# MLP half of the block: hand-over from the up projection's block sums to the two-pass Winograd down projection

A Trainium2 kernel in Tile, reviewed for correctness before it was run.

## The reference

~~~python
import math
import jax, jax.numpy as jnp
from jax import lax
import numpy as np
D_MODEL = 1024
BATCH = 1
SEQ = 1024
DEPTH = 1
DN_HEADS = 8
DN_HEAD_DIM = 128
DN_W = DN_HEADS * DN_HEAD_DIM
DN_CONV = 4
DN_CHUNK = 64
NSA_HEADS = 16
NSA_GROUPS = 4
NSA_REP = NSA_HEADS // NSA_GROUPS
NSA_HEAD_DIM = 64
NSA_W = NSA_HEADS * NSA_HEAD_DIM
NSA_KV_W = NSA_GROUPS * NSA_HEAD_DIM
CMP_LEN = 32
CMP_STRIDE = 16
CMP_HIDDEN = 2 * NSA_HEAD_DIM
SLC_LEN = 64
SLC_TOPK = 8
WINDOW = 256
ATT_QBLK = 128
SLC_QBLK = 64
D_FF = 4 * D_MODEL
IN_WIDTH = 4 * DN_W + 2 * DN_HEADS + NSA_W + 6 * NSA_KV_W + 3 * NSA_HEADS + 2 * D_MODEL
EPS = 1e-6
NEG = -1e30
FORCE = 1e9
kernel_name = "hybrid_gdn_nsa_parallel_block"
def _in_split_points():
    sizes = [3 * DN_W, DN_W, DN_HEADS, DN_HEADS,
             NSA_W, NSA_KV_W, NSA_KV_W, NSA_KV_W, NSA_KV_W, NSA_KV_W, NSA_KV_W, 3 * NSA_HEADS,
             D_MODEL, D_MODEL]
    return [int(v) for v in np.cumsum(sizes)[:-1]]
def rmsnorm(x, gain):
    xf = x.astype(jnp.float32)
    y = xf * lax.rsqrt(jnp.mean(xf * xf, axis=-1, keepdims=True) + EPS)
    return (y * gain.astype(jnp.float32)).astype(x.dtype)
def l2norm(x):
    xf = x.astype(jnp.float32)
    return (xf * lax.rsqrt(jnp.sum(xf * xf, axis=-1, keepdims=True) + EPS)).astype(x.dtype)
def alibi_slopes(n_heads):
    return jnp.asarray(2.0 ** (-8.0 * np.arange(1, n_heads + 1) / n_heads), jnp.float32)
def causal_depthwise_conv(x, w):
    k, c = w.shape
    return lax.conv_general_dilated(x, w[:, None, :].astype(x.dtype), window_strides=(1,),
                                    padding=[(k - 1, 0)], dimension_numbers=('NWC', 'WIO', 'NWC'),
                                    feature_group_count=c)
def chunk_gated_delta_rule(q, k, v, g, beta):
    B, S, H, dk = q.shape
    dv = v.shape[-1]
    C = DN_CHUNK
    N = S // C
    f32 = jnp.float32
    def chunks(t):
        t = t.astype(f32).reshape((B, N, C, H) + t.shape[3:])
        return jnp.moveaxis(t, (1, 3), (0, 2))
    q = chunks(q) * (dk ** -0.5)
    k = chunks(k)
    v = chunks(v)
    beta = chunks(beta)
    gc = jnp.cumsum(chunks(g), axis=-1)
    kb = k * beta[..., None]
    vb = v * beta[..., None]
    causal = jnp.tril(jnp.ones((C, C), bool))
    strict = jnp.tril(jnp.ones((C, C), bool), -1)
    decay = jnp.exp(jnp.where(causal, gc[..., :, None] - gc[..., None, :], -jnp.inf))
    a = jnp.where(strict, jnp.einsum('nbhid,nbhjd->nbhij', kb, k) * decay, 0.0)
    t_mat = a + jnp.eye(C, dtype=f32)
    u = lax.linalg.triangular_solve(t_mat, vb, left_side=True, lower=True)
    w = lax.linalg.triangular_solve(t_mat, kb * jnp.exp(gc)[..., None], left_side=True, lower=True)
    qk = jnp.einsum('nbhid,nbhjd->nbhij', q, k) * decay
    q_dec = q * jnp.exp(gc)[..., None]
    k_end = k * jnp.exp(gc[..., -1:] - gc)[..., None]
    g_last = jnp.exp(gc[..., -1])
    def step(state, inp):
        qd, ke, u_c, w_c, qk_c, gl = inp
        v_new = u_c - jnp.einsum('bhcd,bhde->bhce', w_c, state)
        o = jnp.einsum('bhcd,bhde->bhce', qd, state) + jnp.einsum('bhij,bhje->bhie', qk_c, v_new)
        state = state * gl[..., None, None] + jnp.einsum('bhcd,bhce->bhde', ke, v_new)
        return state, o
    s0 = jnp.zeros((B, H, dk, dv), f32)
    _, o = lax.scan(step, s0, (q_dec, k_end, u, w, qk, g_last))
    return jnp.moveaxis(o, (0, 2), (1, 3)).reshape(B, S, H, dv)
def gated_deltanet(qkv, z, b_logit, a_logit, conv_w, a_log, dt_bias, out_norm):
    B, S, _ = qkv.shape
    f32 = jnp.float32
    qkv = jax.nn.silu(causal_depthwise_conv(qkv, conv_w))
    q, k, v = jnp.split(qkv, 3, axis=-1)
    q = l2norm(q.reshape(B, S, DN_HEADS, DN_HEAD_DIM))
    k = l2norm(k.reshape(B, S, DN_HEADS, DN_HEAD_DIM))
    v = v.reshape(B, S, DN_HEADS, DN_HEAD_DIM)
    beta = jax.nn.sigmoid(b_logit.astype(f32))
    g = -jnp.exp(a_log.astype(f32)) * jax.nn.softplus(a_logit.astype(f32) + dt_bias.astype(f32))
    o = chunk_gated_delta_rule(q, k, v, g, beta)
    o = rmsnorm(o, out_norm) * jax.nn.silu(z.reshape(B, S, DN_HEADS, DN_HEAD_DIM).astype(f32))
    return o.reshape(B, S, DN_W).astype(qkv.dtype)
def cmp_to_slc_overlap(n_cmp, n_sel):
    c0 = np.arange(n_cmp)[:, None] * CMP_STRIDE
    j0 = np.arange(n_sel)[None, :] * SLC_LEN
    ov = np.clip(np.minimum(c0 + CMP_LEN, j0 + SLC_LEN) - np.maximum(c0, j0), 0, None) / CMP_LEN
    return jnp.asarray(ov, jnp.float32)
def compress_blocks(t, pos_emb, w1, w2, idx):
    B, _, G, d = t.shape
    n_cmp = idx.shape[0]
    blk = t[:, idx] + pos_emb[:, None, :].astype(t.dtype)
    blk = jnp.moveaxis(blk, 3, 2).reshape(B, n_cmp, G, CMP_LEN * d)
    return jax.nn.gelu(blk @ w1) @ w2
def window_branch(q, k, v, slopes):
    B, S, G, R, _ = q.shape
    span = WINDOW + ATT_QBLK
    kp = jnp.pad(k, ((0, 0), (WINDOW, 0), (0, 0), (0, 0)))
    vp = jnp.pad(v, ((0, 0), (WINDOW, 0), (0, 0), (0, 0)))
    def block(i):
        t0 = i * ATT_QBLK
        qb = lax.dynamic_slice_in_dim(q, t0, ATT_QBLK, axis=1)
        kb = lax.dynamic_slice_in_dim(kp, t0, span, axis=1)
        vb = lax.dynamic_slice_in_dim(vp, t0, span, axis=1)
        qpos = t0 + jnp.arange(ATT_QBLK)
        kpos = t0 - WINDOW + jnp.arange(span)
        dist = qpos[:, None] - kpos[None, :]
        mask = (dist >= 0) & (dist < WINDOW) & (kpos[None, :] >= 0)
        s = jnp.einsum('bqgrd,bkgd->bgrqk', qb, kb).astype(jnp.float32) - slopes[:, :, None, None] * dist
        p = jax.nn.softmax(jnp.where(mask, s, NEG), axis=-1).astype(vb.dtype)
        return jnp.einsum('bgrqk,bkge->bqgre', p, vb)
    o = lax.map(block, jnp.arange(S // ATT_QBLK))
    return jnp.moveaxis(o, 0, 1).reshape(B, S, G, R, -1)
def selection_branch(q, k, v, sel_idx, slopes):
    B, S, G, R, dk = q.shape
    dv = v.shape[-1]
    n_sel = S // SLC_LEN
    K = sel_idx.shape[-1]
    kblk = jnp.moveaxis(k.reshape(B, n_sel, SLC_LEN, G, dk), 3, 1).reshape(B, G, n_sel, SLC_LEN * dk)
    vblk = jnp.moveaxis(v.reshape(B, n_sel, SLC_LEN, G, dv), 3, 1).reshape(B, G, n_sel, SLC_LEN * dv)
    gather = jax.vmap(jax.vmap(lambda tab, ix: tab[ix]))
    def block(i):
        t0 = i * SLC_QBLK
        qb = lax.dynamic_slice_in_dim(q, t0, SLC_QBLK, axis=1)
        ib = lax.dynamic_slice_in_dim(sel_idx, t0, SLC_QBLK, axis=2)
        flat = ib.reshape(B, G, SLC_QBLK * K)
        kg = gather(kblk, flat).reshape(B, G, SLC_QBLK, K * SLC_LEN, dk)
        vg = gather(vblk, flat).reshape(B, G, SLC_QBLK, K * SLC_LEN, dv)
        kpos = (ib[..., None] * SLC_LEN + jnp.arange(SLC_LEN)).reshape(B, G, SLC_QBLK, K * SLC_LEN)
        qpos = t0 + jnp.arange(SLC_QBLK)
        dist = (qpos[:, None] - kpos)[:, :, None]
        s = jnp.einsum('bqgrd,bgqkd->bgrqk', qb, kg).astype(jnp.float32) - slopes[None, :, :, None, None] * dist
        p = jax.nn.softmax(jnp.where(dist >= 0, s, NEG), axis=-1).astype(vg.dtype)
        return jnp.einsum('bgrqk,bgqke->bqgre', p, vg)
    o = lax.map(block, jnp.arange(S // SLC_QBLK))
    return jnp.moveaxis(o, 0, 1).reshape(B, S, G, R, dv)
def nsa_mixer(q, k_c, v_c, k_s, v_s, k_w, v_w, gate_logits, q_norm, kn_cmp, kn_slc, kn_win,
              cmp_pos_k, cmp_w1_k, cmp_w2_k, cmp_pos_v, cmp_w1_v, cmp_w2_v):
    B, S, _ = q.shape
    G, R, d = NSA_GROUPS, NSA_REP, NSA_HEAD_DIM
    f32 = jnp.float32
    slopes = alibi_slopes(NSA_HEADS).reshape(G, R)
    pos = jnp.arange(S)
    q = (rmsnorm(q.reshape(B, S, NSA_HEADS, d), q_norm) * (d ** -0.5)).reshape(B, S, G, R, d)
    kv = lambda t: t.reshape(B, S, G, d)
    n_cmp = (S - CMP_LEN) // CMP_STRIDE + 1
    idx = np.arange(n_cmp)[:, None] * CMP_STRIDE + np.arange(CMP_LEN)[None, :]
    kc = rmsnorm(compress_blocks(kv(k_c), cmp_pos_k, cmp_w1_k, cmp_w2_k, idx), kn_cmp)
    vc = compress_blocks(kv(v_c), cmp_pos_v, cmp_w1_v, cmp_w2_v, idx)
    cmp_end = jnp.asarray(idx[:, -1])
    dist_c = pos[:, None] - cmp_end[None, :]
    s_c = jnp.einsum('bsgrd,bcgd->bgrsc', q, kc).astype(f32) - slopes[:, :, None, None] * dist_c
    any_valid = (pos >= CMP_LEN - 1).astype(f32)[:, None]
    p_c = jax.nn.softmax(jnp.where(dist_c >= 0, s_c, NEG), axis=-1) * any_valid
    o_cmp = jnp.einsum('bgrsc,bcgd->bsgrd', p_c.astype(vc.dtype), vc)
    n_sel = S // SLC_LEN
    imp = jnp.einsum('bgrsc,cj->bgsj', p_c, cmp_to_slc_overlap(n_cmp, n_sel))
    j = jnp.arange(n_sel)[None, :]
    blk_t = (pos // SLC_LEN)[:, None]
    imp = jnp.where(j <= blk_t, imp, NEG)
    imp = jnp.where((j == blk_t) | (j == 0), FORCE, imp)
    _, sel_idx = lax.top_k(imp, min(SLC_TOPK, n_sel))
    o_slc = selection_branch(q, rmsnorm(kv(k_s), kn_slc), kv(v_s), sel_idx, slopes)
    o_win = window_branch(q, rmsnorm(kv(k_w), kn_win), kv(v_w), slopes)
    gates = jax.nn.sigmoid(gate_logits.astype(f32)).reshape(B, S, G, R, 3)
    o = gates[..., 0:1] * o_cmp + gates[..., 1:2] * o_slc + gates[..., 2:3] * o_win
    return o.reshape(B, S, NSA_W).astype(q.dtype)
def setup_inputs(seed: int = 0) -> dict:
    key = jax.random.key(seed)
    ks = jax.random.split(key, 24)
    f32 = jnp.float32
    L = DEPTH
    def nrm(k, shape, scale):
        return jax.random.normal(k, shape, f32) * scale
    def gain(k, n):
        return 1.0 + 0.02 * jax.random.normal(k, (L, n), f32)
    dt = jnp.exp(jax.random.uniform(ks[4], (L, DN_HEADS), f32, math.log(1e-3), math.log(1e-1)))
    flat = CMP_LEN * NSA_HEAD_DIM
    return {
        "x": nrm(ks[0], (BATCH, SEQ, D_MODEL), 1.0),
        "norm_mix": gain(ks[1], D_MODEL),
        "w_in": nrm(ks[2], (L, D_MODEL, IN_WIDTH), D_MODEL ** -0.5),
        "dn_conv": nrm(ks[3], (L, DN_CONV, 3 * DN_W), DN_CONV ** -0.5),
        "dn_a_log": jnp.log(jax.random.uniform(ks[5], (L, DN_HEADS), f32, 1.0, 16.0)),
        "dn_dt_bias": dt + jnp.log(-jnp.expm1(-dt)),
        "dn_out_norm": gain(ks[6], DN_HEAD_DIM),
        "nsa_q_norm": gain(ks[7], NSA_HEAD_DIM),
        "nsa_k_norm_cmp": gain(ks[8], NSA_HEAD_DIM),
        "nsa_k_norm_slc": gain(ks[9], NSA_HEAD_DIM),
        "nsa_k_norm_win": gain(ks[10], NSA_HEAD_DIM),
        "cmp_pos_k": nrm(ks[11], (L, CMP_LEN, NSA_HEAD_DIM), 0.1),
        "cmp_w1_k": nrm(ks[12], (L, flat, CMP_HIDDEN), flat ** -0.5),
        "cmp_w2_k": nrm(ks[13], (L, CMP_HIDDEN, NSA_HEAD_DIM), CMP_HIDDEN ** -0.5),
        "cmp_pos_v": nrm(ks[14], (L, CMP_LEN, NSA_HEAD_DIM), 0.1),
        "cmp_w1_v": nrm(ks[15], (L, flat, CMP_HIDDEN), flat ** -0.5),
        "cmp_w2_v": nrm(ks[16], (L, CMP_HIDDEN, NSA_HEAD_DIM), CMP_HIDDEN ** -0.5),
        "w_proj_dn": nrm(ks[17], (L, DN_W, D_MODEL), DN_W ** -0.5),
        "w_proj_nsa": nrm(ks[18], (L, NSA_W, D_MODEL), NSA_W ** -0.5),
        "w_out": nrm(ks[19], (L, D_MODEL, D_MODEL), D_MODEL ** -0.5),
        "norm_mlp": gain(ks[20], D_MODEL),
        "w_up": nrm(ks[21], (L, D_MODEL, D_FF), D_MODEL ** -0.5),
        "w_down": nrm(ks[22], (L, D_FF, D_MODEL), D_FF ** -0.5),
    }
def reference(x, norm_mix, w_in, dn_conv, dn_a_log, dn_dt_bias, dn_out_norm,
              nsa_q_norm, nsa_k_norm_cmp, nsa_k_norm_slc, nsa_k_norm_win,
              cmp_pos_k, cmp_w1_k, cmp_w2_k, cmp_pos_v, cmp_w1_v, cmp_w2_v,
              w_proj_dn, w_proj_nsa, w_out, norm_mlp, w_up, w_down):
    splits = _in_split_points()
    for l in range(DEPTH):
        h = rmsnorm(x, norm_mix[l])
        (dn_qkv, dn_z, dn_b, dn_a, ns_q, ns_kc, ns_vc, ns_ks, ns_vs, ns_kw, ns_vw, ns_gate,
         gate_dn, gate_nsa) = jnp.split(h @ w_in[l], splits, axis=-1)
        o_dn = gated_deltanet(dn_qkv, dn_z, dn_b, dn_a, dn_conv[l], dn_a_log[l], dn_dt_bias[l], dn_out_norm[l])
        o_ns = nsa_mixer(ns_q, ns_kc, ns_vc, ns_ks, ns_vs, ns_kw, ns_vw, ns_gate,
                         nsa_q_norm[l], nsa_k_norm_cmp[l], nsa_k_norm_slc[l], nsa_k_norm_win[l],
                         cmp_pos_k[l], cmp_w1_k[l], cmp_w2_k[l], cmp_pos_v[l], cmp_w1_v[l], cmp_w2_v[l])
        mix = jax.nn.sigmoid(gate_dn) * (o_dn @ w_proj_dn[l]) + jax.nn.sigmoid(gate_nsa) * (o_ns @ w_proj_nsa[l])
        x = x + mix @ w_out[l]
        h2 = rmsnorm(x, norm_mlp[l])
        x = x + jnp.square(jax.nn.relu(h2 @ w_up[l])) @ w_down[l]
    return x
_drawn_inputs = setup_inputs
def setup_inputs(seed=0):
    import zlib
    import numpy as np
    out = dict(_drawn_inputs(seed))
    spreads = {}
    factors = {'norm_mix': 4.202,
     'dn_out_norm': 8.0,
     'nsa_q_norm': 8.0,
     'nsa_k_norm_cmp': 107.304,
     'nsa_k_norm_slc': 24.492,
     'nsa_k_norm_win': 25.612,
     'cmp_pos_k': 8.0,
     'cmp_pos_v': 26.704,
     'norm_mlp': 12.792}
    for name, (base, spread) in spreads.items():
        noise = np.random.default_rng([zlib.crc32(name.encode()), seed]).standard_normal(out[name].shape)
        drawn = base * np.exp(spread * noise) if base else spread * noise
        out[name] = __import__('jax').numpy.asarray(drawn.astype(out[name].dtype))
    for name, factor in factors.items():
        out[name] = (out[name] * factor).astype(out[name].dtype)
    return out
~~~

## The kernel before

This version produced NaN or inf:

~~~text
NonfiniteError: acd_143 has 65536 nan elements, 100%
~~~

Parts that the change does not touch are left out, as marked.

~~~python
from contextlib import ExitStack
from types import SimpleNamespace
import numpy as np
import concourse.bass as bass
import concourse.tile as tile
from concourse import mybir
from concourse._compat import with_exitstack
F32 = mybir.dt.float32
F32R = mybir.dt.float32r
BF16 = mybir.dt.bfloat16
AF = mybir.ActivationFunctionType
OP = mybir.AluOpType
AX = mybir.AxisListType
PSUM = bass.MemoryType.PSUM
DRAM = bass.MemoryType.DRAM
S = 1024
D = 1024
NT = 8
NDN = 8
NG = 4
NCMP = 63
DFF = 4096
EPS = 1e-6
BIG = 1e35
FLT_MIN = 1.17549435e-38
ASTR = 128 * 128 + 128
CH = 64
WB = 5
CONST = (("ident", "tri", "blk", "ones", "anyv"), ("m1", "m2", "l1", "l2"),
# ... lines 30 to 94 left out
def prep(I):
    f = np.float32
    I = {k: np.asarray(v, dtype=f) for k, v in I.items()}
# ... lines 98 to 127 left out
def body(ctx: ExitStack, tc: tile.TileContext, A, out):
    nc = tc.nc
    V, SC, GP, PE, SY = nc.vector, nc.scalar, nc.gpsimd, nc.tensor, nc.sync
    _, AT, _, _ = constants()
    PL, stacks = SimpleNamespace(), {}
    def pool(n, bufs=1, side="left", **kw):
        stacks[n] = ExitStack()
        setattr(PL, n, stacks[n].enter_context(tc.tile_pool(name=n, bufs=bufs, side=side, **kw)))
    def bank(n, bufs):
        pool(n, bufs, space=PSUM)
    def shut(*names):
        for n in names:
            stacks.pop(n).close()
    cp = ctx.enter_context(tc.tile_pool(name="consts", bufs=1))
    wp = ctx.enter_context(tc.tile_pool(name="wp", bufs=1))
    pool("cq")
    dr = ctx.enter_context(tc.tile_pool(name="scratch", bufs=1, space=DRAM))
# ... lines 145 to 163 left out
    def load_consts(pool, i):
        n = f"cst{i}"
        cst[i] = pool.tile([128, A[n].shape[1]], F32, name=n, bufs=1)
# ... lines 167 to 178 left out
    sm_raw = PL.pa.tile([128, 8, 64], F32, name="smr")
    SY.dma_start(sm_raw, A["w_sm"])
    cols = cp.tile([128, A["cols"].shape[1]], F32, name="cols")
    SY.dma_start(cols, A["cols"])
    for half in range(2):
        for k in range(8):
            xs.append(PL.pa.tile([128, 512], F32, name=f"x{half}{k}"))
            SY.dma_start(xs[-1], A["x"][k, :, half * 512:(half + 1) * 512])
        if half == 0:
            load_consts(cp, 0)
            cp_raw = [wp.tile([128, 4, 128], F32, name="wr", bufs=3) for _ in range(2)]
# ... lines 190 to 192 left out
    rows = cp.tile([128, A["rows"].shape[1]], F32, name="rows")
    SY.dma_start(rows, A["rows"][0].partition_broadcast(128))
    mhalf = cp.tile([128, 64], F32, name="mhalf")
# ... lines 196 to 200 left out
    def root_rows(sa, ps, tag, sb, r4, rd=None):
        p = ps.tile([128, 512], F32, name=tag)
# ... lines 203 to 205 left out
        d = sb.tile([128, 512], F32, name="rd" if rd is None else "tmp", bufs=rd or 1)
# ... lines 207 to 209 left out
        p = ps.tile([128, 512], F32, name=tag)
        mm(p, K("ones"), flat(d), True, True)
        return p
    gcd = dr.tile([8, 1024], F32, name="gcd")
    ond = dr.tile([8, 128, 1024], F32, name="ond")
    odd = dr.tile([8, 128, 1024], F32, name="odd")
    mxd = dr.tile([8, 128, 1024], F32, name="mxd")
    gtd = dr.tile([16, 128, 1024], F32, name="gtd")
    nsd = dr.tile([16, 128, 1024], F32, name="nsd")
    x1d = dr.tile([8, 128, 1024], F32, name="x1d")
    acd = dr.tile([16, 7, 128, 512], F32, name="acd")
    nvd = dr.tile([2, 1024, 256], F32, name="nvd")
    asc = [dr.tile([NT, ASTR], F32, name=f"asc{i}") for i in range(2)]
    xzs = [dr.tile([2, NT, ASTR], F32, name=f"xzs{i}") for i in range(2)]
    def parts(wr, w=128):
        wh = wp.tile([128, 4, w], F32R, name="wh", bufs=WB)
        wl = wp.tile([128, 4, w], F32R, name="wl", bufs=WB)
# ... lines 227 to 229 left out
    def unit(src):
        ks = []
        for i in range(2):
            wr = wp.tile([128, 4, 128], F32, name="wr", bufs=3)
# ... lines 234 to 236 left out
    hh = PL.hp.tile([128, 8, S], F32R, name="hh")
    hl = PL.hp.tile([128, 8, S], F32R, name="hl")
# ... lines 239 to 241 left out
    HALF = [slice(0, 512), slice(512, 1024)]
    turn_g = [0]
    def gtile(w=512):
        turn_g[0] += 1
        if turn_g[0] % 2:
            return PL.gb.tile([128, w], F32, name="g") if hasattr(PL, "gb") else PL.pT.tile([128, w], F32, name="T")
        return PL.ga.tile([128, w], F32, name="g")
# ... lines 249 to 254 left out
    rows_r = PL.hp.tile([128, 2, 512], F32, name="rr")
    col_r = PL.hp.tile([128, 8], F32, name="cr")
# ... lines 257 to 261 left out
    def x_sums(half):
        sa = [PL.pa.tile([128, 512], F32, name=f"sa{i}") for i in range(2)]
        for k in range(8):
# ... lines 265 to 267 left out
            sq = PL.pa.tile([128, 512], F32, name="sq", bufs=4)
# ... lines 269 to 287 left out
    CX = {}
    exT = PL.pb.tile([64, S], F32, name="exT")
    CX["x", 0] = PL.pb.tile([128, 2 * S], F32, name="cx")
# ... lines 291 to 303 left out
    p_sm, p_cp = [PL.pc.tile([128, 512], F32, name="c") for _ in range(2)]
# ... lines 305 to 310 left out
    gq = PL.cq.tile([128, 2, NT, NG, 8], F32, name="gq")
    gates = PL.cq.tile([128, NT, 48], F32, name="gates")
    gc = PL.cq.tile([128, 8, NT], F32, name="gc")
    eg = PL.cq.tile([128, 8, NT], F32, name="eg")
    ek = PL.cq.tile([128, 8, NT], F32, name="ek")
    beta = PL.cq.tile([128, 8, NT], F32, name="beta")
    hbeta = PL.cq.tile([128, 8, NT], F32, name="hbeta")
    beg = PL.cq.tile([128, 8, NT], F32, name="beg")
    def gating():
        pb = PL.pb
        ext = PL.pt.tile([128, NT, 64], F32, name="tp")
# ... lines 322 to 327 left out
        for qb in range(4):
            sl = pb.tile([128, 4, 32], F32, name="sl", bufs=2)
            V.tensor_copy(sl, ident[:, 32 * qb:32 * qb + 32].unsqueeze(1).to_broadcast([128, 4, 32]))
            pg = PL.ps.tile([128, NT, 4, 4, 3], F32, name="s")
# ... lines 332 to 338 left out
        th = pb.tile([128, 8, NT], F32, name="th")
# ... lines 340 to 342 left out
        xa = pb.tile([128, 8, NT], F32, name="xa")
        V.tensor_tensor(xa, ext[:, :, 8:16].rearrange("p t h -> p h t"),
                        rows[:, 8:16].unsqueeze(2).to_broadcast([128, 8, NT]), OP.add)
        e = pb.tile([128, 8, NT], F32, name="e")
        V.scalar_tensor_tensor(e, xa, -1.0, xa, op0=OP.mult, op1=OP.max)
        act(e, e, AF.Exp, scale=-1.0)
        na = pb.tile([128, 8], F32, name="na")
        act(na, rows[:, 0:8], AF.Exp)
        V.tensor_scalar(na, na, -1.0, None, op0=OP.mult)
        s1 = pb.tile([128, 8, NT], F32, name="s1")
# ... lines 353 to 355 left out
        s2 = pb.tile([128, 8, NT], F32, name="th")
        V.tensor_tensor(s2, s1, s1, OP.mult)
        ln = pb.tile([128, 8, NT], F32, name="ln")
# ... lines 359 to 365 left out
        pg = PL.pc.tile([128, 64], F32, name="c")
        mm(pg, K("tri"), ln.rearrange("p h t -> p (h t)"), True, True)
        act(gc, pg.rearrange("p (h t) -> p h t", t=NT))
        pg = PL.pc.tile([128, 64], F32, name="c")
# ... lines 370 to 374 left out
        pg = PL.pc.tile([64, 128], F32, name="c")
        PE.transpose(pg, gc.rearrange("p h t -> p (h t)"), ident)
        gct = pb.tile([64, 128], F32, name="gct")
        act(gct, pg)
        SY.dma_start(gcd.rearrange("h (t k) -> (h t) k", k=128), gct)
    kcb = PL.cq.tile([128, NG, 128], F32, name="kcb")
    vcb = PL.cq.tile([128, NG, 128], F32, name="vcb")
    def cp_prep(u):
        CX["w", u] = unit(A["w_cp"][u])
    def cp_rows(u, half):
        if half == 0:
            CX["x", u] = PL.pb.tile([128, 2 * S], F32, name="cx")
# ... lines 387 to 389 left out
    def cmp_load(v):
        pos = PL.pb.tile([128, 16], F32, name="pos", bufs=2)
        SY.dma_start(pos, A["cpos"][v])
        CX["pos", v] = pos
        CX["w2", v] = PL.pb.tile([128, 64], F32, name="w2", bufs=2)
        SY.dma_start(CX["w2", v], A["cw2"][v])
    def cmp_hidden(u, i):
        v = u // 2
        x = CX["x", u]
        w1 = wp.tile([128, 4, 128], F32, name="wr", bufs=3)
        SY.dma_start(w1, A["cw1"][v, i])
        if i == 0:
            CX["h", u] = PL.ps.tile([128, 2, NCMP], F32, name="s")
# ... lines 403 to 407 left out
        if u % 2 == 0:
            if i == 0:
                CX["pb", v] = PL.pb.tile([128, 4, 128], F32, name="pb")
            p = CX["pb", v]
            t_ = PL.pb.tile([128, 4, 128], F32, name="pt")
# ... lines 413 to 416 left out
    def cmp_act(u):
        pb = PL.pb
        bp = PL.pc.tile([128, 1], F32, name="c")
        for j in range(4):
            mm(bp, CX["pb", u][:, j, :], K("ones")[:, 0:1], j == 0, j == 3)
        bias = pb.tile([128, 1], F32, name="bias", bufs=2)
        V.tensor_copy(bias, bp)
        a = pb.tile([128, 2, 2, NCMP], F32, name="ga", bufs=1)
        for i in range(2):
            act(a[:, i], CX["h", 2 * u + i], AF.Identity, bias=bias)
        b = pb.tile([128, 2, 2, NCMP], F32, name="gb", bufs=1)
# ... lines 428 to 435 left out
    def cmp_out(u):
        pb = PL.pb
        pc = PL.pc.tile([128, 4, 64], F32, name="c")
# ... lines 439 to 446 left out
        kr = pb.tile([64, 4, 64], F32, name="ga")
        act(kr[:NCMP], pc[:NCMP], AF.Copy, scale=0.5)
        sq = pb.tile([64, 4, 64], F32, name="gb")
        V.tensor_tensor(sq[:NCMP], kr[:NCMP], kr[:NCMP], OP.mult)
        ss = pb.tile([64, 4], F32, name="kss")
        V.tensor_reduce(ss[:NCMP], sq[:NCMP], axis=AX.X, op=OP.add)
        rk = pb.tile([64, 4], F32, name="krk")
# ... lines 454 to 456 left out
        kcs = pb.tile([64, NG, 2, 64], F32, name="pt")
# ... lines 458 to 460 left out
    def cmp_keys():
        pt = PL.pc.tile([128, 4, 64], F32, name="c")
# ... lines 463 to 487 left out
    zer = pd.tile([128, 1024], F32, name="gcB", bufs=1)
# ... lines 489 to 493 left out
    og = pd.tile([128, 1], F32, name="og", bufs=1)
    V.tensor_scalar(og, cols[:, 16:17], 0.5, None, op0=OP.mult)
    qcol = pd.tile([128, 1], F32, name="qcol", bufs=1)
# ... lines 497 to 501 left out
    def t4(name, bufs, n=128):
        return pd.tile([128, 4, n], F32, name=name, bufs=bufs)
    def t2(name, bufs):
        return PL.p2.tile([128, 4, 128], F32, name=name, bufs=bufs)
    zs = [pd.tile([128, 4, 128], F32, name=f"zs{i}", bufs=1) for i in range(2)]
# ... lines 507 to 510 left out
    qks = [pd.tile([128, 6, 64], F32, name=f"qk{i}", bufs=1) for i in range(3)]
# ... lines 512 to 514 left out
    def flip(src, pool="pt", name="tp"):
        pt = getattr(PL, pool).tile([128, 4, 128], F32, name=name)
# ... lines 517 to 519 left out
    def four(l, r):
        p = PL.ps.tile([128, 4, r.shape[2]], F32, name="s")
# ... lines 522 to 524 left out
    def each(l, r):
        p = PL.ps.tile([128, 4, 64], F32, name="s")
# ... lines 527 to 530 left out
    def pairs(l, r):
        p = PL.ps.tile([128, 4, 64], F32, name="s")
# ... lines 533 to 545 left out
    def head(h, s0):
        H = {}
        a_, xz = asc[h % 2], xzs[h % 2]
        S4 = [slice(0, 4), slice(4, 8)]
        def decay_rows():
            H["gcB"] = gcB = pd.tile([128, S], F32, name="gcB", bufs=1)
# ... lines 552 to 554 left out
        def conv(s, half):
# ... lines 556 to 558 left out
            xp = pd.tile([128, 515], F32, name="xp", bufs=2)
# ... lines 560 to 575 left out
        def k_natural(half):
            sl = S4[half]
            ps = flip(H.pop(("ac", 1, half)))
            sq = t4("tmp", 1)
            act(sq, ps, AF.Square)
            ss = pd.tile([128, 4], F32, name="ss", bufs=4)
# ... lines 582 to 621 left out
        def blocks():
            ab = pd.tile([64, 16, 16], F32, name="ab", bufs=1)
            SY.dma_start(ab, diag(a_))
            xi = pd.tile([64, 2, 16, 16], F32, name="xi", bufs=1)
            X = xi[:, 0]
            V.memset(X, 0.0)
            V.memset(X.rearrange("p a b -> p (a b)")[:, 0:256:17], 1.0)
            xt = pd.tile([64, 64], F32, name="xt", bufs=1)
# ... lines 630 to 642 left out
        def row_decay():
            gcB = H["gcB"]
            H["gl"] = gl = pd.tile([128, 16], F32, name="gl", bufs=2)
            act(gl, gcB[:, CH - 1::CH], AF.Exp)
            act(gcB, gcB, AF.Exp)
        def q_sums(half):
            sq = t4("tmp", 1)
            act(sq, H["ac", 0, half], AF.Square)
            ps = PL.pt.tile([128, 4], F32, name="tp")
# ... lines 652 to 654 left out
            rq = pd.tile([128, 4], F32, name="rq", bufs=4)
# ... lines 656 to 658 left out
        def k_q(half):
            ac = H.pop(("ac", 0, half))
            dt = H["qk", half][:, 1:5]
            V.tensor_tensor(dt, dt, pairs(H["kT", half], ac), OP.mult)
            w = pd.tile([128, 4, 256], F32, name="wq", bufs=2)
# ... lines 664 to 666 left out
        def v_natural(half):
            ps = flip(H.pop(("ac", 2, half)))
            v_ = t4("vb", 2)
            V.tensor_tensor(v_, ps, b3(hbeta[:, h, S4[half]]), OP.mult)
# ... lines 671 to 693 left out
        def u_w(half):
            z, vb = zs[half], H["vb", half]
            u = t2("u", 2)
            p = PL.ps.tile([128, 4, 128], F32, name="s")
# ... lines 698 to 706 left out
        def chunk(c):
            half, i, q = c // 8, (c % 8) // 2, c % 2
            P_ = slice(64 * q, 64 * q + 64)
            Q_ = slice(64 - 64 * q, 128 - 64 * q)
# ... lines 711 to 714 left out
            ps = PL.pc.tile([128, 128], F32, name="c")
# ... lines 716 to 720 left out
            if c < 15:
                p2 = PL.pc.tile([128, 128], F32, name="c")
                mm(p2, H["ke", half][:, i, :], vn, True, True)
                H["S"] = Sn = PL.p2.tile([128, 128], F32, name="St", bufs=2)
# ... lines 725 to 731 left out
        def out_norm(half):
# ... lines 733 to 735 left out
            ss = PL.p2.tile([128, 4], F32, name="oss", bufs=4)
# ... lines 737 to 775 left out
    def fill_rows(src, dst):
# ... lines 777 to 779 left out
        def go(half):
            ps = gtile()
            proj(ps, w[0], half)
            x = PL.pf.tile([128, 512], F32, name="fx", bufs=2)
# ... lines 784 to 787 left out
    def fill_nb(u):
        w, X = [], {}
        def prep():
            for kp in range(4):
                wr = wp.tile([128, 2, 256], F32, name="wr", bufs=3)
                SY.dma_start(wr, A["w_nb"][u, kp])
                wh = wp.tile([128, 2, 256], F32R, name="wh", bufs=WB)
                wl = wp.tile([128, 2, 256], F32R, name="wl", bufs=WB)
                split(wr, wh, wl)
                w.append((wh, wl))
        def go(t):
# ... lines 799 to 802 left out
            x = PL.p2.tile([128, 256], F32, name="nx", bufs=4)
# ... lines 804 to 809 left out
            ss = PL.p2.tile([128, 4], F32, name="fss", bufs=2)
# ... lines 811 to 815 left out
        def turn(t):
            tk = slice(t * 128, (t + 1) * 128)
            x = X.pop(t)
            pt = PL.pt.tile([128, 2, 128], F32, name="tp")
            for i in range(2):
                PE.transpose(pt[:, i, :], x[:, i * 128:(i + 1) * 128], ident)
            o = PL.p2.tile([128, 2, 128], F32, name="fo", bufs=2)
# ... lines 823 to 837 left out
    for h in range(NDN):
        head(h, s)
        last = s
        s += 8
        fills = gts if h == 7 else nbs[6:] if h == 6 else [nbs[h], gts.pop(0)]
        for prep_, go_ in fills:
            at(s - 2, 2, prep_)
# ... lines 845 to 847 left out
    END, FULL = last + 24, last + 28
    def tail_b():
# ... lines 850 to 852 left out
        for i in range(2):
            vns.append(PL.p2.tile([128, 128], F32, name=f"vn{i}", bufs=1))
# ... lines 855 to 868 left out
    def sparse_setup():
# ... lines 870 to 878 left out
        onesr = pn.tile([128, 128], F32R, name="onesr")
        identb, capd, capw = [pn.tile([128, w], BF16, name=f"cb{i}") for i, w in enumerate((128, 64, 64))]
        for o, n in ((identb, "ident"), (capd, "capd"), (capw, "capw"), (onesr, "ones")):
            V.tensor_copy(o, K(n))
        raw = pn.tile([128, 256], F32, name="junk", bufs=2)
        SY.dma_start(raw, A["kcc"])
        far = pn.tile([128, 256], F32R, name="far")
        V.tensor_copy(far, raw)
        QC = [[pn.tile([128, 4, 128], F32R, name=f"qc{i}{j}") for j in range(4)] for i in range(2)]
# ... lines 888 to 892 left out
        nsp = [pn.tile([128, 80], F32, name=f"nsp{i}") for i in range(2)]
        for a in nsp:
            GP.memset(a, 0.0)
        mts = [pn.tile([128, 112], F32R, name=f"mts{i}") for i in range(2)]
        for a in mts:
            V.tensor_copy(a, nsp[0][:, 0:1].to_broadcast([128, 112]))
        O = PL.po.tile([128, 2, 256], F32, name="o")
    def keys(g):
        p = PL.pr if g % 2 else PL.pn
        ks = p.tile([128, 2, S], F32R, name="ks")
        kd = p.tile([128, 2, S], F32R, name="kd")
        vv = p.tile([128, NT, 2, 64], F32, name="vv")
        kk[g] = ks, kd, vv
        keys_half(g, 0)
    def keys_half(g, c):
# ... lines 908 to 910 left out
        ra, rb = [PL.pn.tile([128, 2, 512], F32, name=n) for n in ("ra", "rb")]
# ... lines 912 to 922 left out
    def queries(g, t):
        raw = PL.pn.tile([128, 4, 128], F32, name="qraw", bufs=3)
# ... lines 925 to 935 left out
    def item(i, g, t):
        X = {}
# ... lines 938 to 943 left out
        def load():
# ... lines 945 to 947 left out
            X["qn"] = qn = PL.pn.tile([128, 2, 128], F32, name="qn", bufs=2)
            SY.dma_start(qn, nsd[8 + 2 * g:10 + 2 * g, :, t * 128:(t + 1) * 128].rearrange("a p t -> p a t"))
        def parts():
            qr = X["qr"]
            X["qd"] = qd = PL.pn.tile([128, 4, 128], F32R, name="qd", bufs=5)
# ... lines 953 to 957 left out
        def cmp_scores():
            psc = PL.pm.tile([128, 4, 64], F32, name="m")
# ... lines 960 to 963 left out
            pc = PL.pn.tile([128, 4, 64], F32, name="pc", bufs=4)
            mx = PL.pn.tile([128, 4], F32, name="cmx", bufs=2)
            sm = PL.pn.tile([128, 4], F32, name="csm", bufs=2)
# ... lines 967 to 973 left out
        def cmp_choose():
            pc, sm = X["pc"], X["sm"]
            rc = PL.pn.tile([128, 4], F32, name="rc", bufs=2)
            V.reciprocal(rc, sm)
            if t >= 4:
                pp = PL.pn.tile([128, 4, 64], F32, name="pp", bufs=2)
# ... lines 980 to 982 left out
                pr = PL.pn.tile([128, 16, 4], F32, name="pr", bufs=2)
                V.tensor_reduce(pr.rearrange("p a b -> p (a b)"), pp.rearrange("p r c -> p c r"), axis=AX.X, op=OP.add)
                im = PL.pn.tile([128, 16], F32, name="im", bufs=2)
# ... lines 986 to 990 left out
                m8 = PL.pn.tile([128, 8], F32, name="m8", bufs=2)
# ... lines 992 to 997 left out
        def choice():
            X["ch"] = p = PL.pm.tile([80, 128], F32, name="m")
# ... lines 1000 to 1003 left out
        def cmp_turn():
            p = PL.pm.tile([128, 2, 128], F32, name="m")
# ... lines 1006 to 1008 left out
        def cmp_part():
            p = X["pT"]
            X["pT"] = pT = PL.pn.tile([128, 2, 128], F32, name="PT", bufs=2)
            act(pT, p)
        def cmp_values():
            pT = X["pT"]
            p = PL.pm.tile([128, 256], F32, name="m")
# ... lines 1016 to 1018 left out
        def cmp_out():
            p = X["acc"]
            X["acc"] = acc = PL.pn.tile([128, 256], F32, name="acc", bufs=4)
            act(acc, p)
        def peak(br, r, a, b):
            t0, n = spans[br]
            w = b - a
            if "mx" not in X:
                X["mx"] = PL.pn.tile([128, 2, 4], F32, name="mx", bufs=2)
                if t >= 4:
                    X["mx2"] = PL.pn.tile([128, 4], F32, name="mx2", bufs=2)
            ps = PL.pS.tile([128, 512], F32, name="S")
            mm(ps[:, :w], qc()[0:96, r, :], kk[g][0][0:96, br, t0 * 128 + a:t0 * 128 + b], True, True)
            mask = msel[:, 128 * (7 - t):] if br == 0 else mwin[:, 128 * (3 - n):]
            junk = PL.pn.tile([128, 512], F32, name="junk", bufs=2)
# ... lines 1034 to 1042 left out
        def peak_rows():
            X["pk"] = p = PL.pm.tile([112, 128], F32, name="m")
# ... lines 1045 to 1049 left out
        def weights(br, k):
            ks, kd, vv = kk[g]
            kt = slice(k * 128, (k + 1) * 128)
            ps = PL.pT.tile([128, 4, 128], F32, name="T")
# ... lines 1054 to 1059 left out
            P = PL.pr.tile([128, 4, 128], F32, name="P", bufs=5)
# ... lines 1061 to 1066 left out
            elif ("one", br) in X:
                X["sum", br] = s = PL.pr.tile([128, 4, 128], F32, name=f"sum{br}", bufs=2 - br)
                adds.tensor_tensor(s, X.pop(("one", br)), P, OP.add)
            else:
                X["one", br] = P
        def values(br, k, first, last):
            vv = kk[g][2]
            P = X.pop((br, k))
            for hf in range(2):
                mm(O[hf * 64:hf * 64 + 64, br], vv[:, k, br, :], g2(P[:, 2 * hf:2 * hf + 2, :]), first, last)
        def total(br):
            X["tot", br] = p = PL.pm.tile([128, 2, 128], F32, name="m")
            for hf in range(2):
                mm(p[hf * 64:hf * 64 + 64], ones[:, 0:64], g2(X["sum", br][:, 2 * hf:2 * hf + 2, :]), True, True)
        def share(br):
            b = PL.pr.tile([128, 256], F32, name="bs", bufs=3)
            V.transpose(b, g2(X["tot", br]))
            c = PL.pr.tile([128, 8], F32, name="coef", bufs=4)
            V.reciprocal(c, b[:, 0::32])
            V.tensor_tensor(c, c, gq[:, br, t, g], OP.mult)
            X["bs", br] = b = PL.pr.tile([128, 256], F32, name="bs", bufs=3)
# ... lines 1088 to 1134 left out
    D_ = {}
    def dn_rows(half):
        D_["o", half] = oh, ol = [PL.pr.tile([128, 8, 512], F32R, name=n) for n in ("oh", "ol")]
        for k in range(0, 8, 2):
            raw = PL.pn.tile([128, 2, 512], F32, name="ra" if k % 4 else "rb")
# ... lines 1140 to 1143 left out
    def dn_part(half, c, j):
        oh, ol = D_["o", half]
        ks = D_["w", half, c]
        if j == 0:
            D_["y"] = PL.ga.tile([128, 512], F32, name="g")
# ... lines 1149 to 1152 left out
    def dn_gate(half, c):
        sl = slice(half * 512, half * 512 + 512)
        th = PL.pr.tile([128, 512], F32, name="th", bufs=1)
# ... lines 1156 to 1180 left out
    def big(right):
        return (PL.pf if right else PL.pe).tile([128, 8, 512], F32R, name="big")
    def t512(p, name, bufs=None):
        return p.tile([128, 512], F32, name=name, **({} if bufs is None else dict(bufs=bufs)))
    rows_o, mixes, ks = [], [], {}
    for half in range(2):
        rows_o.append([PL.py.tile([128, 8, 512], F32R, name="o") for _ in range(2)])
# ... lines 1188 to 1216 left out
    CB = 3
# ... lines 1218 to 1235 left out
    def root(half):
        return root_rows(sums[half], PL.pq, "Q", PL.pw, PL.p5.tile([128, 4], F32, name="r4", bufs=1), 2)
    def sub(o, a, b, eng=None):
        (eng or GP).tensor_tensor(o, a, b, OP.subtract)
    R = {}
# ... lines 1241 to 1255 left out
            V.scalar_tensor_tensor(b12[j], x1[1][j], cols[:, 8 + j:9 + j], r, op0=OP.mult, op1=OP.mult)
            sub(raw[:, j], b12[j], raw[:, j], V)
            b22.append(t512(PL.p5, "c", 8))
            V.scalar_tensor_tensor(b22[j], x1[1][4 + j], cols[:, 12 + j:13 + j], r, op0=OP.mult, op1=OP.mult)
        def second(j):
            t.append(t512(PL.p5, "c", 8))
            sub(t[j], b22[j], raw[:, j], V)
            parts_of("T2", t[j], j)
        head(0)
        for j in range(4):
            if j < 3:
                head(j + 1)
            second(j)
        yield
        for j in range(4):
            sub(b12[j], b22[j], b12[j])
            parts_of("T3", b12[j], j)
        R["T4"], R["T1"] = big(False), big(False)
        for j in range(4):
            sub(raw[:, 4 + j], raw[:, 4 + j], t[j])
            parts_of("T4", raw[:, 4 + j], j)
        yield
        for j in range(4):
            parts_of("T1", raw[:, j], j)
        R["B22"] = big(False)
        for j in range(4):
            parts_of("B22", b22[j], j, GP)
        yield
    def weights_of(blocks, p, home):
        a11, a12, a21, a22 = [blocks.get(b) for b in ("a11", "a12", "a21", "a22")]
        if p == 6:
            t = t512(home, "tmp", 2)
            sub(t, a22, a11, V)
            src = t
        else:
            src = {1: a11, 2: a12, 4: a22, 7: a11, 5: a21, 3: a12}[p]
        if p == 5:
            GP.tensor_tensor(a21, a21, a22, OP.add)
        wh = wp.tile([128, 512], F32R, name="wh", bufs=WB)
        wl = wp.tile([128, 512], F32R, name="wl", bufs=WB)
        split(src, wh, wl)
        if p == 6:
            sub(a12, a12, t)
        return wh, wl
    W = {}
    def up_load(n, *blocks):
        for b in blocks:
            if n < NP:
                i, k = int(b[1]) - 1, int(b[2]) - 1
                a = t512(PL.pw, b, 2 if b == "a22" else None)
                SY.dma_start(a.rearrange("p (a b) -> p a b", a=4), A["w_u"][2 * n + i][:, 4 * k:4 * k + 4])
                W[n, b] = a
    SIDE = {1: "B11", 2: "B21", 6: "T2", 4: "T4", 7: "T3", 5: "T1", 3: "B22"}
    U, F_, H, rest = {}, {}, {}, []
    def up_prep(n, p):
        if p == 1 and n < 4:
            up_load(n, "a11", "a21", "a12")
            if n < 2:
                up_load(n, "a22")
        w = {b: W.get((n, b)) for b in ("a11", "a12", "a21", "a22")}
        F_[n, p] = weights_of(w, p, PL.pw)
        if p == 1:
            sub(w["a11"], w["a11"], w["a21"])
        if p == 5:
            up_load(n + 2, "a22")
            if n >= 2:
                up_load(n + 2, "a11", "a21", "a12")
    def up_out(n, p, x):
        act(x, x, AF.Relu)
        act(x, x, AF.Square)
        H[n, p] = x
        if p:
            SY.dma_start(acd[n, p - 1], x)
        else:
            rest.append(n)
    def up_sums(n):
        b11, b21, b22, b12 = [H.pop((n, p)) for p in (1, 2, 3, 0)]
        sub(b11, b12, b11, V)
        t = t512(PL.p5, "c", 8)
        sub(t, b22, b11, V)
        sub(b12, b22, b12)
        sub(b21, b21, t)
        for p, x in [(7, b12), (5, b11), (6, t), (4, b21)]:
            SY.dma_start(acd[n, p - 1], x)
    def up_mm(n, p):
        wh, wl = F_.pop((n, p))
        b = R[SIDE[p]]
        if p in (1, 2, 4, 5):
            ps = t512(PL.pq, "Q" if p == 1 else "V")
            if p in (1, 5):
                U[n, "q" if p == 1 else "w"] = ps
        else:
            ps = U[n, "w" if p == 3 else "q"]
        for k in range(4):
            ck = slice(k * 128, (k + 1) * 128)
            first, last = k == 0 and p in (1, 2, 4, 5), k == 3
            mm(ps, wh[:, ck], b[:, k], first, False)
            mm(ps, wh[:, ck], b[:, 4 + k], False, False)
            mm(ps, wl[:, ck], b[:, k], False, last)
        n_sum = rest.pop() if rest else None
        if p in (1, 6, 7):
            U[n, p] = x = t512(PL.p5, *{1: ("u", 4), 6: ("b", 4), 7: ("c", 8)}[p])
            act(x, ps)
        elif p == 4:
            x = t512(PL.p5, "c", 8)
            V.tensor_tensor(x, U[n, 7], ps, OP.add)
            up_out(n, 2, x)
        else:
            x = U.pop((n, {2: 1, 5: 7, 3: 6}[p]))
            V.tensor_tensor(x, x, ps, OP.add)
            up_out(n, {2: 1, 5: 3, 3: 0}[p], x)
        if n_sum is not None:
            up_sums(n_sum)
    NP, LEAD = 16, 4
    order = [(n, p) for n in range(4) for p in (1, 2)]
    for n in range(NP):
        order += [(n, p) for p in (1, 2) if n >= 4]
        order += [(n, 6)] + [(n - 1, 3)] * (n > 0) + [(n, p) for p in (7, 4, 5)]
    order.append((NP - 1, 3))
    J, NC = 8, 2
    turns = [(1, 2, 6, 5, 7, 3, 4), (1, 5, 6, 3, 7, 2, 4)]
    dorder = [(n, i, p) for n in range(NC) for p in turns[n] for i in range(J)]
    ADDS = {1: [(0, 0)], 2: [(0, 0)], 6: [(0, 1)], 4: [(1, 0)], 7: [(1, 0), (1, 1)], 5: [(1, 1)], 3: [(0, 1)]}
    LAST = {7: "a11", 3: "a12", 5: "a21", 4: "a22"}
    RING = 6
    DW, DB, G_, DP, X1 = {}, {}, {}, {}, {}
    def down_load(n, i, b):
        if n < NC:
            k = 2 * (J * n + i)
            m, d = int(b[1]) - 1, int(b[2]) - 1
            DW[n, i, b] = t = t512(PL.pg if d == 0 else PL.ph, b, J)
            SY.dma_start(t, A["w_d"][k + d, m])
    def down_side(q):
        if q < len(dorder):
            n, i, p = dorder[q]
            DB[q] = t = t512(PL.pg, "bb", RING)
            SY.dma_start(t, acd[J * n + i, p - 1])
    def down_prep(q):
        n, i, p = dorder[q]
        w = {b: DW.get((n, i, b)) for b in ("a11", "a12", "a21", "a22")}
        wgt = weights_of(w, p, PL.ph)
        ah = PL.pg.tile([128, 512], F32R, name="ah", bufs=5)
        al = PL.pg.tile([128, 512], F32R, name="al", bufs=5)
        split(DB.pop(q), ah, al)
        if n and p == 1:
            sub(w["a11"], w["a11"], w["a21"])
        e = q - J - 5
        if 0 <= e < J:
            sub(DW[0, e, "a11"], DW[0, e, "a11"], DW[0, e, "a21"])
        G_[n, i, p] = wgt, (ah, al)
        if p in LAST:
            down_load(n + 1, i, LAST[p])
        down_side(q + RING)
    def down_mm(n, i, p):
        (wh, wl), (ah, al) = G_.pop((n, i, p))
        at_ = turns[n].index(p)
        fresh = p in (1, 2, 4, 5)
        key = {1: "q", 6: "q", 7: "q", 5: "w", 3: "w"}.get(p, "v")
        if fresh and i == 0:
            DP[key] = [t512(PL.pq, "QV"[(at_ + n) % 2]) for _ in range(4)]
        for j in range(4):
            ps = DP[key][j]
            cj = slice(j * 128, (j + 1) * 128)
            mm(ps, wh[:, cj], ah, fresh and i == 0, False)
            mm(ps, wh[:, cj], al, False, False)
            mm(ps, wl[:, cj], ah, False, i == J - 1)
        if i < J - 1:
            return
        for j in range(4):
            for m, h in ADDS[p]:
                c = 4 * m + j
                x = X1[c, h]
                V.tensor_tensor(x, x, DP[key][j], OP.add)
                if n == NC - 1 and not any((m, h) in ADDS[o] for o in turns[n][at_ + 1:]):
                    SY.dma_start(out[c * 128:(c + 1) * 128, HALF[h]], x)
    for half, c in [(half, c) for c in range(CB) for half in range(2)] + [(half, c) for half in range(2) for c in range(CB, 8)]:
        out_proj(half, c)
        if (half, c) == (1, CB):
            norm_first(root(0))
    todo = list(order)
    ready = 0
    def run_up(q):
        nonlocal ready
        while ready < min(len(order), q + 1 + LEAD):
            up_prep(*order[ready])
            ready += 1
        up_mm(*order[q])
    END_U = order.index((NP - 1, 7))
    for q in range(len(order)):
        if q == 2:
            second = norm_second(root(1))
        if q in (2, 7, 8):
            next(second)
        run_up(q)
        if q == END_U:
            shut("pf")
            pool("pg", side="right")
            for i in range(J):
                down_load(0, i, "a11")
                if i < RING:
                    down_side(i)
    shut("p5", "pe", "pw")
    pool("ph")
    for i in range(J):
        down_load(0, i, "a12")
        if i % 2:
            c = i // 2
            X1[c, 0] = t512(PL.ph, f"x{c}0", 1)
            SY.dma_start(X1[c, 0], x1d[c, :, HALF[0]])
    for b in ("a21", "a22"):
        for i in range(J):
            down_load(0, i, b)
    for h, m in [(1, 0), (1, 1), (0, 1)]:
        for c in range(4 * m, 4 * m + 4):
            X1[c, h] = t512(PL.ph, f"x{c}{h}", 1)
            SY.dma_start(X1[c, h], x1d[c, :, HALF[h]])
    ready = 0
    for q in range(len(dorder)):
        while ready < min(len(dorder), q + 1 + LEAD):
            down_prep(ready)
            ready += 1
        down_mm(*dorder[q])
    shut("pg", "ph", "pq")
_INS = ["x", "w_dn", "w_gt", "w_sm", "w_cp", "w_nb", "w_pd", "w_pn", "w_o", "w_u", "w_d", "cols", "rows", "cw1", "cpos",
        "cw2", "cst0", "cst1", "cst2", "kx", "kcc"]
def kernel(**inputs):
    import concourse.bacc as _bacc
    from concourse.bass_utils import run_bass_kernel_spmd as _run
    arrays = prep(inputs)
    nc = _bacc.Bacc("TRN2", target_bir_lowering=False, num_devices=1)
    A, feed = {}, {}
    for n in _INS:
        feed[f"in_{n}_dram"] = arrays[n]
        A[n] = nc.dram_tensor(f"in_{n}_dram", arrays[n].shape, F32, kind="ExternalInput").ap()
    out = nc.dram_tensor("out_0_dram", (D, S), F32, kind="ExternalOutput").ap()
    with tile.TileContext(nc) as tc:
        body(tc, A, out)
    r = _run(nc, [feed], core_ids=[0])
    return np.ascontiguousarray(r.results[0]["out_0_dram"].reshape(D, S).T).reshape(1, S, D)
~~~

## The change

The MLP multiplies 2x2 blocks with the seven-product Winograd scheme. The up phase stores seven right-hand sides per slice in the DRAM scratch `acd`, and the down phase streams them back in two passes of eight slices. Each slice's derived sides are formed by `up_sums` one product late, so that they overlap the next slice. The change runs that deferred step for the last slice before the up-phase pools close, so that all 16 x 7 sides exist when the down phase reads them.

~~~diff
--- before.py
+++ after.py
@@ -1453,8 +1453,9 @@
             for i in range(J):
                 down_load(0, i, "a11")
                 if i < RING:
                     down_side(i)
+    up_sums(rest.pop())
     shut("p5", "pe", "pw")
     pool("ph")
     for i in range(J):
         down_load(0, i, "a12")
~~~

## The check

The check is the build for the chip, then a run in the instruction-level simulator with its race detector on. The run must end, and the outputs must be finite and agree with the reference within bounds. The ways it can end:

A. it passes
B. a data race: two accesses to the same memory (SBUF, PSUM or DRAM) that nothing orders, a PSUM bank conflict among them
C. a semaphore race: a wait that different increments can meet, or an increment or clear that is not ordered with a wait and can change what the wait sees
D. deadlock or hang: instructions wait on each other for ever, whether the build finds the cycle, the simulator stops, or the run times out
E. NaN or inf turns up in an output or on the way
F. wrong values: finite, but they differ from the reference by more than the check allows
G. a read of memory that was never written or still holds another tile's data, or an access out of bounds
H. the build refuses the kernel: no space, an operand or instruction that the hardware rules do not allow, or a check of the builder such as low-precision accumulation
I. the chip stops the program with an error

## The review, before the run

**The earlier NaN.** `up_mm` takes `n_sum = rest.pop() if rest else None` before `up_out(n, 0, x)` appends to `rest`. Slice 14 is appended at (14,3) and popped at (15,7). Slice 15 is appended at (15,3), the last entry of `order`, so nothing popped it and `acd[15, 3..6]` stayed unwritten. The 65536 elements are one 128 x 512 side. The first such read is `down_side` for (1, 7, 5).

**The new call.** After the loop `rest == [15]`, and `H` holds (15,1), (15,2), (15,3) and (15,0), so every pop succeeds. `up_out` writes indices 0, 1, 2 and `up_sums` writes 6, 4, 5, 3, so all seven sides are covered.

**Slots and pools.** Slice 15 needs one more "c" tile out of 8, with `x7` and `x4` of that slice live. This matches earlier slices. `PL.p5` is still open, because `shut("p5", "pe", "pw")` is the next line. No wait cycle appears.

**Ordering.** The in-place subtractions of `b11` and `b21` follow the `up_out` stores of the same tiles. The stores to `acd` precede the slice-15 loads in the code. Tile tracks both the SBUF and the DRAM tiles, so no new race appears.

**Up algebra.** `a11` becomes A11-A21 after product 1. Product 6 forms t = A22-(A11-A21) = S2 and then runs `sub(a12, a12, t)`, giving S4. `order` puts (n,2) before (n,6), so product 2 sees the original A12. `up_sums` gives T1, T2, T3 and B21-T2, consistent with adding product 4. Safe.

**Down PSUM.** Pass 0 puts products 1, 6, 7 in Q, product 2 and then 5, 3 in V, and product 4 in Q. Pass 1 puts 1, 6, 7 in V, 5, 3 in Q, 2 in Q and 4 in V. Each group of four is free before reuse, and the start flag is set only for `fresh and i == 0`. Safe.

**Output stores.** In pass 1, products 3, 7, 2 and 4 finish (0,1), (1,1), (0,0) and (1,0). All 16 pieces are stored once.

**Down weights, pass 0.** The turn is (1,2,6,5,7,3,4). The delayed `a11` subtraction for slice e runs at q = e+13, after product 1 at q = e and before product 6 at q = e+16. Product 2 precedes product 6. Safe.

**Down weights, pass 1: the least trustworthy place.** The turn is (1,5,6,3,7,2,4), so product 6 comes before product 2. `weights_of` overwrites `a12` in place at p == 6 (`sub(a12, a12, t)`), and its table uses the same tile for `2: a12` and `3: a12`.

Product 3 correctly gets S4 = A12-S2. Product 2 then also gets S4, although it needs A12. Nothing restores or reloads the tile: `down_load(n + 1, i, "a12")` with n = 1 does nothing, because `n < NC` fails.

Host preparation cannot rescue this. With one value X for both products, C11 needs X = A12. C12 expands to A11·B12 + (S2+X)·B22 and needs X = A12-S2.

The result is that pass 1 adds (A12-S2)·B21 to block (0,0), for all eight slices. Output features 0-511 over tokens 0-511 lose S2·B21.

**Size of the error.** The bad term spans 8 x 128 = 1024 of 4096 hidden rows, with S2 a combination of three weight blocks. Its spread is about sqrt(3·1024/4096) = 0.87 of the whole down product's. With `norm_mlp` near 12.8, hidden values are around 200 rms, so the error is also of order 170. It is finite and far beyond rounding.

The previous run stopped at a read feeding pass 1, so no complete output of this turn order had been compared.

**Other failures.** Every `acd` side is now written, so NaN and unwritten reads look closed. The added instructions repeat forms that already built.

Chances: A 4%, B 2%, C 1%, D 2%, E 2%, F 86%, G 1%, H 1%, I 1%.

Forecast: F

## The result

The version gave wrong values.

~~~text
output 0 (1, 1024, 1024): relative error 4.291e-01 (under 2e-2 is asked for); farthest at (0, 419, 132): -518.212158203125 for 289.9679260253906
~~~

## The repair

A later version passed the same check. Against the failing version:

~~~diff
--- before.py
+++ after.py
@@ -1367,19 +1367,19 @@
         if n_sum is not None:
             up_sums(n_sum)
     NP, LEAD = 16, 4
     order = [(n, p) for n in range(4) for p in (1, 2)]
     for n in range(NP):
         order += [(n, p) for p in (1, 2) if n >= 4]
         order += [(n, 6)] + [(n - 1, 3)] * (n > 0) + [(n, p) for p in (7, 4, 5)]
     order.append((NP - 1, 3))
     J, NC = 8, 2
-    turns = [(1, 2, 6, 5, 7, 3, 4), (1, 5, 6, 3, 7, 2, 4)]
+    turns = [(1, 2, 6, 5, 7, 3, 4), (2, 1, 5, 6, 3, 7, 4)]
     dorder = [(n, i, p) for n in range(NC) for p in turns[n] for i in range(J)]
     ADDS = {1: [(0, 0)], 2: [(0, 0)], 6: [(0, 1)], 4: [(1, 0)], 7: [(1, 0), (1, 1)], 5: [(1, 1)], 3: [(0, 1)]}
     LAST = {7: "a11", 3: "a12", 5: "a21", 4: "a22"}
     RING = 6
     DW, DB, G_, DP, X1 = {}, {}, {}, {}, {}
     def down_load(n, i, b):
         if n < NC:
             k = 2 * (J * n + i)
             m, d = int(b[1]) - 1, int(b[2]) - 1
~~~

## Why

**The fault.** In the second pass of the down projection, product 2 multiplies by a weight tile that product 6 has already overwritten. The lines are the second tuple of `turns`, `(1, 5, 6, 3, 7, 2, 4)`, and these in `weights_of`:

`src = {1: a11, 2: a12, 4: a22, 7: a11, 5: a21, 3: a12}[p]`

`if p == 6:` / `sub(a12, a12, t)`

Products 2 and 3 name the same tile. Product 2 needs the loaded A12, and product 3 needs A12-S2, where S2 = A21+A22-A11 is the `t` of product 6. The in-place subtraction is therefore correct only if 2 comes before 6 and 3 comes after it.

**Order of events.** Pass 0 runs `(1, 2, 6, 5, 7, 3, 4)`, which obeys that rule. Pass 1 forms S2 at product 6, leaves A12-S2 in `a12`, uses it rightly for 3 and then wrongly for 2. Nothing reloads the tile in between, since `down_load` does nothing when `n < NC` fails, and n + 1 = 2 = `NC`.

**Arithmetic.** `ADDS[2]` is `[(0, 0)]`, so only block (0,0) is hurt, and it lacks the sum of S2·B21 over eight slices. The worst element reported, (0, 419, 132), is token 419 and feature 132. Both are below 512, so it lies in that block.

The missing term covers 8 x 128 = 1024 of the 4096 hidden rows, with three weight blocks in S2. Its spread is about sqrt(3·1024/4096) = 0.87 of the full product's. Confined to one output block of four, that gives 0.87/2, about 0.43, if the check's figure is a ratio of norms. The tool reports 4.291e-01.

The hidden layer gives a full product near 200 rms, so the bad term is near 173 rms. The largest deviation shown, -518 against 290, is about 808, or 4.7 times that. This is plausible for the extreme of 262144 elements.

**The change under review.** `up_sums(rest.pop())` did its work: the NaN message is gone, and the line stays in the version that passed. It let pass 1 read written sides throughout, and so exposed an order that no earlier run shown had compared.

**The repair.** Its only functional change is the second tuple, now `(2, 1, 5, 6, 3, 7, 4)`. Product 2 splits `a12` before product 6 touches it, and product 3 still comes after 6. Product 1 still precedes 5 and 6, so the subtraction `a11 - a21` still happens before `a21` becomes the sum and before S2 is formed. This removes the cause and does not merely quieten the check.

The PSUM tags follow from the position through `"QV"[(at_ + n) % 2]`. With n = 1, product 2 takes V, 1 with 6 and 7 takes Q, 5 with 3 takes V, and 4 takes V. Each V group has been added out before the next one starts. The four output blocks are now stored after 1, 3, 7 and 4, once each.

**What is not settled.** Other orders for pass 1 that keep 2 before 6, 3 after 6, and 1 before 5, 6 and 7 would satisfy the weight rules, but none of them is run here. They can also shift the tags: `(1, 2, 5, 6, 3, 7, 4)` would give 5 the V tag while the group of 1, 6 and 7 still holds V. The buffer count of `pq` is in lines left out.

## On a chip

Yes, a chip would give the same kind of wrong output block, silently. The overwrite and the later read are ordered operations on one tile, so the result does not depend on timing; this rests on the kernel's code, and no chip run is shown.

## The review in hindsight

The review was right. The deciding step was to set the in-place `sub(a12, a12, t)` at product 6 beside the table entries `2: a12` and `3: a12`, and then to walk each tuple of `turns` separately. Pass 0 satisfied the rule and pass 1 did not.

It also closed the two escapes: it showed that no reload happens, and that no host layout could make one value serve both products.

Its size estimate held up. It predicted damage in features 0-511 over tokens 0-511, and the worst element lies there. The figure of 0.87 of the product, halved for one block in four, agrees with the reported 4.291e-01. The run gives no ground to fault any step.

## What to carry to other kernels

When an operand is overwritten in place to save space, write down for each product which version of the tile it needs, and test every schedule against that list, each pass on its own. That one permutation is safe in one pass does not show that a different one is safe in another.

When a change cures a NaN or an unwritten read, review the code downstream of that read as new: here the earlier run stopped before any complete result could be compared. If a reordering also selects buffers or PSUM tags by position, recount those too.
